# A change to a kernel

A Trainium2 kernel in Tile. Each change is traced through the code before it is run; then its result is given, and at the end why.

## The inputs

From the reference program:

~~~python
D_MODEL = 1024
BATCH = 1
SEQ = 256
DEPTH = 2
GRID_W = 64
CTX_LEN = 256
HEAD_DIM = 64
ROPE_BASE = 10000.0
Q_BLOCK = 128
NORM_EPS = 1e-6
LN_EPS = 1e-5
CONV_CH = D_MODEL // 2
CONV_WIDTH = 31
GQA_HEADS = (D_MODEL // 2) // HEAD_DIM
GQA_KV_HEADS = GQA_HEADS // 4
GQA_GROUP = GQA_HEADS // GQA_KV_HEADS
GQA_Q_W = GQA_HEADS * HEAD_DIM
GQA_KV_W = GQA_KV_HEADS * HEAD_DIM
EVEN_IN = 2 * CONV_CH + GQA_Q_W + 2 * GQA_KV_W
EVEN_MIX = CONV_CH + GQA_Q_W
DIFF_HEADS = D_MODEL // (2 * HEAD_DIM)
DIFF_V_DIM = 2 * HEAD_DIM
DIFF_QK_W = DIFF_HEADS * 2 * HEAD_DIM
ODD_IN = 3 * DIFF_QK_W
FFN_DIM = (7 * D_MODEL) // 2
N_EXPERTS = 8
TOP_K = 2
N_EVEN = (DEPTH + 1) // 2
N_ODD = DEPTH // 2
kernel_name = 'hybrid_conv_gqa_diffattn_moe_dit'
_drawn_inputs = setup_inputs
def setup_inputs(seed: int = 0) -> dict:
    key = jax.random.key(seed)
    ks = iter(jax.random.split(key, 32))
    f32 = jnp.float32
    D, F = D_MODEL, FFN_DIM
    def nrm(shape, scale):
        return jax.random.normal(next(ks), shape, f32) * scale
    def gain(shape):
        return 1.0 + nrm(shape, 0.02)
    return {
        'x': nrm((BATCH, SEQ, D), 1.0),
        'c': nrm((BATCH, D), 1.0),
        'ctx': nrm((BATCH, CTX_LEN, D), 1.0),
        'c_ctx': nrm((D,), 1.0),
        'ada_w': nrm((DEPTH, D, 6 * D), 0.5 * D ** -0.5),
        'ada_b': nrm((DEPTH, 6 * D), 0.02),
        'norm1_g': gain((DEPTH, D)),
        'norm2_g': gain((DEPTH, D)),
        'ev_w_in': nrm((N_EVEN, D, EVEN_IN), D ** -0.5),
        'ev_conv_w': nrm((N_EVEN, CONV_WIDTH, CONV_CH), CONV_WIDTH ** -0.5),
        'ev_ln_g': gain((N_EVEN, CONV_CH)),
        'ev_ln_b': nrm((N_EVEN, CONV_CH), 0.02),
        'ev_q_norm_g': gain((N_EVEN, HEAD_DIM)),
        'ev_k_norm_g': gain((N_EVEN, HEAD_DIM)),
        'ev_w_out': nrm((N_EVEN, EVEN_MIX, D), EVEN_MIX ** -0.5),
        'ev_ffn_wg': nrm((N_EVEN, D, F), D ** -0.5),
        'ev_ffn_wu': nrm((N_EVEN, D, F), D ** -0.5),
        'ev_ffn_wd': nrm((N_EVEN, F, D), F ** -0.5),
        'od_w_in': nrm((N_ODD, D, ODD_IN), D ** -0.5),
        'od_lam': nrm((N_ODD, 4, HEAD_DIM), 0.1),
        'od_subln_g': gain((N_ODD, DIFF_V_DIM)),
        'od_w_out': nrm((N_ODD, DIFF_HEADS * DIFF_V_DIM, D), (DIFF_HEADS * DIFF_V_DIM) ** -0.5),
        'od_router_w': nrm((N_ODD, D, N_EXPERTS), D ** -0.5),
        'od_moe_wg': nrm((N_ODD, N_EXPERTS, D, F), D ** -0.5),
        'od_moe_wu': nrm((N_ODD, N_EXPERTS, D, F), D ** -0.5),
        'od_moe_wd': nrm((N_ODD, N_EXPERTS, F, D), F ** -0.5),
        'final_norm_g': gain((D,)),
    }
def setup_inputs(seed=0):
    import zlib
    import numpy as np
    out = dict(_drawn_inputs(seed))
    spreads = {}
    factors = {'norm1_g': 5.401,
     'norm2_g': 3.923,
     'ev_ln_g': 8.0,
     'ev_ln_b': 8.0,
     'ev_q_norm_g': 8.0,
     'ev_k_norm_g': 8.0,
     'od_lam': 3.533,
     'od_subln_g': 8.0,
     'final_norm_g': 2.783}
    for name, (base, spread) in spreads.items():
        noise = np.random.default_rng([zlib.crc32(name.encode()), seed]).standard_normal(out[name].shape)
        drawn = base * np.exp(spread * noise) if base else spread * noise
        out[name] = __import__('jax').numpy.asarray(drawn.astype(out[name].dtype))
    for name, factor in factors.items():
        out[name] = (out[name] * factor).astype(out[name].dtype)
    return out
~~~

## The kernel

This version passes the check below. Parts that the changes do not touch are left out, as marked.

~~~python
import math
from contextlib import ExitStack
import numpy as np
import concourse.bass as bass
import concourse.tile as tile
from concourse import mybir
from concourse.masks import make_identity
F32 = mybir.dt.float32
F32R = mybir.dt.float32r
I32 = mybir.dt.int32
AF = mybir.ActivationFunctionType
OP = mybir.AluOpType
AX = mybir.AxisListType
D = 1024
F = 3584
NE = 8
LAM_INIT = 0.8 - 0.6 * float(np.exp(-0.3))
class Stream:
    def __init__(self, nc, pool, source, order, raw):
        self.nc, self.pool, self.source = nc, pool, source
        self.rawfree = list(raw)
        self.log = []
        self.order = order
        self.tiles, self.left, self.parts = {}, {}, {}
        self.free = [(f"whi{i}", f"wlo{i}") for i in range(4)]
        self.home = set(self.free)
        self.slot = {}
# ... lines 28 to 37 stand in the diff
    def more(self, tags):
        self.free += tags
        self.home |= set(tags)
    def fewer(self, tags):
        self.home -= set(tags)
        self.free = [t for t in self.free if t in self.home]
# ... lines 44 to 56 stand in the diff
            if len(t) > src.shape[1]:
                b = src.shape[2] // 2
                src = [src[:, i // 2:i // 2 + 1, i % 2 * b:i % 2 * b + b] for i in range(4)]
            else:
                n = src.shape[1] // len(t)
                src = [src[:, i * n:(i + 1) * n] for i in range(len(t))]
            for x, y in zip(t, src):
                self.nc.sync.dma_start(x.rearrange("p (a b) -> p a b", a=y.shape[1]), y)
        else:
            self.nc.sync.dma_start(t.rearrange("p (a b) -> p a b", a=src.shape[1]), src)
# ... lines 67 to 81 stand in the diff
    def raw(self, key):
        self.log.append(("n", key))
        if self.order is None and key not in self.tiles:
            self.load(key)
        assert key in self.tiles, key
        t = self.tiles[key]
        t = t if isinstance(t, tuple) else (t,)
        n = 4 // len(t)
        return [t[g // n][:, g % n * 512:g % n * 512 + 512] for g in range(4)]
    def split(self, key, half):
        assert key in self.tiles, key
        assert self.free, key
        t = self.tiles[key]
        if isinstance(t, tuple):
            n = len(t) // 2
            src = t[half * n:(half + 1) * n]
        else:
            src = [t[:, half * 1024:(half + 1) * 1024]]
        tags = self.free.pop(0)
        hi = self.pool.tile([128, 1024], F32R, name="whi", tag=tags[0], bufs=1)
        lo = self.pool.tile([128, 1024], F32R, name="wlo", tag=tags[1], bufs=1)
        n = 1024 // len(src)
        for i, x in enumerate(src):
            self.nc.scalar.copy(hi[:, i * n:(i + 1) * n], x)
        self.parts[key, half] = (hi, lo)
        self.slot[key, half] = tags
        self.pending.append((key, src, hi, lo))
    def low(self):
        while self.pending:
            key, src, hi, lo = self.pending.pop(0)
            n = 1024 // len(src)
            for i, x in enumerate(src):
                c = slice(i * n, i * n + n)
                self.nc.vector.tensor_tensor(lo[:, c], x, hi[:, c].bitcast(F32), op=OP.subtract)
            self.used(key)
    def step(self, n=1):
        if self.order is None:
# ... lines 119 to 121 left out
        while n > 0 and self.free and self.next_split < len(self.splits):
            key, half = self.splits[self.next_split]
            if key not in self.tiles or self.ticks - self.born[key] < self.lag:
                return
            self.split(key, half)
            self.next_split += 1
            n -= 1
    def get(self, key, half):
        self.log.append(("s", key, half))
        if self.order is None:
            if key not in self.tiles:
                self.load(key)
            self.split(key, half)
            self.low()
        else:
            while (key, half) not in self.parts:
                k = self.splits[self.next_split]
                if k[0] not in self.tiles:
                    self.low()
                self.split(*k)
                self.next_split += 1
        if any(r[2] is self.parts[key, half][0] for r in self.pending):
            self.low()
        return self.parts[key, half]
    def done(self, key, *halves):
        for h in halves:
            self.parts.pop((key, h))
            tags = self.slot.pop((key, h))
            if tags in self.home:
                self.free.append(tags)
def build(nc, tc, a, out, order, dbg=None, stop=None):
    ctx = ExitStack()
    pool = ctx.enter_context(tc.tile_pool(name="sb", bufs=1))
    psum = ctx.enter_context(tc.tile_pool(name="ps", bufs=1, space=bass.MemoryType.PSUM))
    ctx.enter_context(tc.manual_schedule())
    def T(shape, name, dt=F32, tag=None, bufs=1):
        return pool.tile(shape, dt, name=name, tag=tag or name, bufs=bufs)
    PB = {"mm": 4, "tr": 2, "av": 1, "ad": 1}
    def PS(tag, shape=None):
        t = psum.tile([128, 512], F32, name=tag, tag=tag, bufs=PB[tag])
        return t
    def W(name="w", n=512):
        t = pool.tile([128, 512], F32, name=name, tag="w", bufs=3)
        return t[:, :n]
    def SM(n, name="sm", dt=F32):
        return pool.tile([128, n], dt, name=name, tag=f"sm{n}_{dt}", bufs=12)
    dump = (lambda n, t: dbg(n, t)) if dbg else (lambda n, t: None)
    mm = nc.tensor.matmul
    def mm3(o, L, R, first, last):
        mm(o, L[0], R[0], start=first, stop=False)
        mm(o, L[0], R[1], start=False, stop=False)
        mm(o, L[1], R[0], start=False, stop=last)
    def parts(hi, lo, src):
        nc.scalar.copy(hi, src)
        nc.vector.tensor_tensor(lo, src, hi.bitcast(F32), op=OP.subtract)
# ... lines 177 to 208 left out
    ws = Stream(nc, pool, source, order, raws)
# ... lines 210 to 226 left out
    load_x(2)
    load_x(3)
    ws.start()
    ropc = T([128, 2, 2, 64], "ropc")
    cwn = T([31, 512], "cwn", tag="b4")
    gq = T([128, 64], "gq")
    gk = T([128, 64], "gk")
    rw = T([128, 8, 8], "rw")
    def bc(t, src, n):
        nc.scalar.dma_start(t, bass.AP(tensor=src.tensor, offset=src.offset, ap=[[0, 128], [1, n]]))
    def late_inputs():
        nc.scalar.dma_start(cwn, a["ev_conv_w"][0])
        nc.scalar.dma_start(ropc, a["rope"])
        bc(gq, a["ev_q_norm_g"], 64)
        bc(gk, a["ev_k_norm_g"], 64)
        nc.scalar.dma_start(cst, a["cst"])
        nc.scalar.dma_start(rw, a["od_router_w"][0].rearrange("(k p) n -> p k n", p=128))
    U = cst[:, 0:128]
    iota = cst[:, 128:256]
    rev = cst[:, 256:264]
# ... lines 247 to 252 stand in the diff
        nc.tensor.transpose(o, i, ident[:i.shape[0], :i.shape[0]])
    p = PS("tr")
    tr(p[:, 0:24], rows)
    tr(p[:, 128:256], prm)
    prmT = T([128, 128], "prmT")
    lnT = T([128, 8], "lnT")
    s32 = T([128, 8, 32], "s32")
    nc.vector.memset(s32, 0.0)
    sel = T([128, 2], "sel")
    nc.vector.tensor_reduce(sel, ident.rearrange("p (g s) -> p s g", g=4)[:, 0:2], op=OP.add, axis=AX.X)
    nc.scalar.activation(s32[:, :, 0:2].rearrange("p k s -> p s k"), p[:, 0:16].rearrange("p (s k) -> p s k", s=2), AF.Silu)
    nc.vector.tensor_copy(lnT, p[:, 16:24])
    nc.vector.tensor_copy(prmT, p[:, 128:256])
    mod = {}
    def ada_half(l, m, half, tag="ad", evac="ad"):
        if half == 0:
            mod[l, m] = T([128, 8, 2], f"mod{l}{m}")
        t = mod[l, m]
        ps = PS(tag)
        for kk in range(2):
            key = ("ada", l, m * 4 + half * 2 + kk)
            for i, x in enumerate(ws.raw(key)):
                mm(ps[32 * i:32 * i + 32], s32[:, kk * 4 + i, :], x, start=kk == 0, stop=kk == 1)
# ... lines 276 to 284 left out
        b0 = l * 48 + m * 8 + half * 4
        bias = prmT[:, b0:b0 + 4].unsqueeze(2).to_broadcast([128, 4, 2])
        nc.vector.tensor_tensor(t[:, half * 4:half * 4 + 4], ps[:, 0:8].rearrange("p (j s) -> p j s", j=4), bias, op=OP.add)
# ... lines 288 to 291 left out
    def run(g, n=10 ** 9):
        for _ in range(n):
            try:
                next(g)
# ... lines 296 to 298 left out
    def norm_cols(l, which):
        g = prmT[:, 96 + 16 * which + 8 * l:96 + 16 * which + 8 * l + 8].unsqueeze(2).to_broadcast([128, 8, 2])
        A = T([128, 8, 2], f"nA{l}{which}")
        nc.vector.scalar_tensor_tensor(A, mod[l, 1 + 3 * which], 1.0, g, op0=OP.add, op1=OP.mult)
# ... lines 303 to 312 left out
    def powm(src, n, scale, eps):
        v = SM(n, "v")
        nc.vector.tensor_scalar(v, src, scale, eps, op0=OP.mult, op1=OP.add)
# ... lines 316 to 330 left out
    def xn_tiles(n):
        c = [T([128, 2, 1024], "xnA", tag="cA")] + ([T([128, 2, 1024], "xnB", tag="cB")] if n > 2 else [])
        return [c[i // 2][:, i % 2, :] for i in range(n)]
    def norm_T(xn, AB, hi, lo, dst=None, tags=("mm",), ks=range(8)):
# ... lines 335 to 337 left out
        for k in ks:
# ... lines 339 to 341 left out
            h = W("h", n * 128) if dst is None else dst[:, k]
            if n == 2 and k % 2:
                nc.vector.tensor_scalar(h, p[:, 0:256], A[:, k, 0:1], B[:, k, 0:1], op0=OP.mult, op1=OP.add)
            else:
                nc.scalar.activation(h[:, 0:256], p[:, 0:256], AF.Identity, scale=A[:, k, 0:1], bias=B[:, k, 0:1])
            if n > 2:
                nc.vector.tensor_scalar(h[:, 256:512], p[:, 256:512], A[:, k, 1:2], B[:, k, 1:2], op0=OP.mult,
                                        op1=OP.add)
            if hi is not None:
                if prev is not None:
                    parts(hi[:, k - 1, :], lo[:, k - 1, :], prev)
                prev = h
            yield
        if hi is not None:
            parts(hi[:, ks[-1], :], lo[:, ks[-1], :], prev)
    def norm_into(xn, AB, h, use, ks=range(8)):
        for i, _ in enumerate(norm_T(xn, AB, *h, tags=("tr", "tr", "av"), ks=ks)):
# ... lines 359 to 363 left out
    def new_h(name):
        return (T([128, 8, 512], name + "hi", F32R, tag="hThi"), T([128, 8, 512], name + "lo", F32R, tag="hTlo"))
# ... lines 366 to 369 left out
    def scale_half(h):
        c = slice(h * 4, h * 4 + 4)
        gain = prmT[:, 96 + h * 4:100 + h * 4].unsqueeze(2).to_broadcast([128, 4, 2])
        nc.vector.scalar_tensor_tensor(A[:, c], mod[0, 1][:, c], 1.0, gain, op0=OP.add, op1=OP.mult)
    def ag_w(kind, jj):
        return [[t.rearrange("p (k n) -> p k n", k=4) for t in ws.get(("win", kind, jj), h)] for h in range(2)]
    def ag_mm(o, un, j, ks):
        for k in ks:
            mm3(o, [t[:, k % 4, (j % 2) * 128:(j % 2) * 128 + 128] for t in un[k // 4]], [t[:, k, :] for t in hT],
                k == 0, k == 7)
    spares = [("b0", "b1"), ("b2", "b3")]
# ... lines 381 to 390 left out
    def use(k, which=(0, 1)):
        if k % 4 == 0:
            for i, u in enumerate((una, ung)):
# ... lines 394 to 401 left out
    h1 = [ada_half(0, 1 - i, 1, t, t) for i, t in enumerate(("ad", "av"))]
    for k, _ in enumerate(norm_T(xn, AB, *hT, tags=("tr", "tr", "av"), ks=range(4))):
# ... lines 404 to 417 left out
    for k, _ in enumerate(norm_T(xn, AB, *hT, tags=("tr", "tr", "av"), ks=range(4, 8)), 4):
# ... lines 419 to 440 left out
    cacc = T([128, 4, 2, 256], "cacc", tag="cB")
    NP = 17
    cpool = {}
    ready = set()
    def conv_v():
        for j in range(4):
            while j not in ready:
# ... lines 448 to 450 left out
            for w in range(1, 31 - NP):
                nc.vector.scalar_tensor_tensor(cacc[:, j], ypad[:, j, :, w:w + 256], cw[:, j, w:w + 1], cacc[:, j],
                                               op0=OP.mult, op1=OP.add)
                yield
            while (j, "done") not in cpool:
                yield
            nc.vector.tensor_tensor(cacc[:, j], cacc[:, j], cpool[j].rearrange("p (s n) -> p s n", s=2), op=OP.add)
            cpool[j, "added"] = True
            yield
    def conv_p():
        todo = [(j, w) for j in range(4) for w in range(31 - NP, 31)]
        cps = T([128, 2, 512], "cps", tag="s4")
        prod = {}
        def product(i):
            j, w = todo[i]
            first = w == 31 - NP
            if first or i % 2:
                o = pool.tile([128, 512], F32, name="cp", tag="ptlo" if first else "pthi", bufs=2)
# ... lines 469 to 476 left out
        for i, (j, w) in enumerate(todo):
            while made < min(i + 3, len(todo)):
                j1, w1 = todo[made]
                if w1 == 31 - NP and (j1 not in ready or j1 >= 2 and (j1 - 2, "added") not in cpool):
                    if made > i:
                        break
# ... lines 483 to 486 left out
            if w > 31 - NP:
                nc.gpsimd.tensor_tensor(cpool[j], cpool[j], prod.pop(i), op=OP.add)
# ... lines 489 to 492 left out
    def conv_rest():
        while run(convg, 1):
# ... lines 495 to 497 left out
    def gated(j, pa, pg):
# ... lines 499 to 501 left out
        nc.vector.tensor_tensor(y, pa if pa is not None else y, sg.rearrange("p (s n) -> p s n", s=2), op=OP.mult)
        ready.add(j)
# ... lines 504 to 526 left out
    for i, g in enumerate((gq, gk)):
        for t in range(2):
            nc.gpsimd.tensor_tensor(CG[:, i, t], ropc[:, 0, t], g, op=OP.mult)
            gv = g.rearrange("p (x h i) -> p x h i", x=2, h=2)
            sv = ropc[:, 1, t].rearrange("p (x h i) -> p x h i", x=2, h=2)
# ... lines 532 to 534 left out
    def rope(o, x, cos, sin, nh, tmp):
# ... lines 536 to 544 left out
        nc.vector.tensor_tensor(o, o, tmp, op=OP.add)
# ... lines 546 to 548 left out
    un = [[t.rearrange("p (k n) -> p k n", k=4) for t in ws.get(("win", 3, 0), h)] for h in range(2)]
    def kv_proj(t):
        o = bkv[t // 2][:, (t % 2) * 256:(t % 2) * 256 + 256]
        for k in range(8):
            mm3(o, [x[:, k, t * 128:(t + 1) * 128] for x in hT], [x[:, k % 4, :] for x in un[k // 4]], k == 0, k == 7)
# ... lines 554 to 563 left out
    def kv_a(t):
        kv = bkv[t // 2][:, (t % 2) * 256:(t % 2) * 256 + 256]
        w = pool.tile([128, 512], F32, name="kw", tag="p", bufs=4)
        nc.scalar.activation(w[:, 0:128], kv[:, 0:128], AF.Square)
        ss = SM(2)
        nc.vector.tensor_reduce(ss, heads(w[:, 0:128]), op=OP.add, axis=AX.X)
        kst[t] = (kv, w, powm(ss, 2, 1.0 / 64, 1e-6))
        parts(vv[0][:, t], vv[1][:, t], kv[:, 128:256].rearrange("p (g d) -> p g d", g=2))
# ... lines 572 to 579 left out
    def kv_T(t):
# ... lines 581 to 584 left out
        return lambda: parts(kT[0][:, :, t * 128:t * 128 + 256], kT[1][:, :, t * 128:t * 128 + 256],
                             p.rearrange("p (j n) -> p j n", j=2))
    def q_proj(t):
        for k in range(8):
            mm3(bq[t], [x[:, k, t * 128:(t + 1) * 128] for x in hT], [x[:, k % 2, :] for x in un[k // 2]],
                k == 0, k == 7)
    def q_a(t):
# ... lines 592 to 594 left out
        nc.vector.tensor_reduce(ss, heads(sq), op=OP.add, axis=AX.X)
# ... lines 596 to 601 left out
    def q_T(t):
# ... lines 603 to 606 left out
        def evac():
            for g in range(2):
                parts(qT[0][g][:, :, t * 128:(t + 1) * 128], qT[1][g][:, :, t * 128:(t + 1) * 128],
# ... lines 610 to 629 left out
    un = [[t.rearrange("p (k n) -> p k n", k=2) for t in ws.get(("win", 2, i // 2), i % 2)] for i in range(4)]
# ... lines 631 to 655 left out
    for k in range(8):
        mm3(bq[3], [x[:, k, 384:512] for x in hT], [x[:, k % 2, :] for x in un[k // 2]], k == 0, k == 7)
# ... lines 658 to 676 left out
    def fill(n):
        while n > 0 and fillers:
# ... lines 679 to 688 left out
    def row_exp(sc, nm, sm=None):
        pt = pool.tile([128, 512], F32, name="p", tag="p", bufs=4)[:, :sc.shape[1]]
        sm = SM(1, "sum") if sm is None else sm
# ... lines 692 to 694 left out
    def ev_A(i):
# ... lines 696 to 701 left out
        mm3(sc, q, k, True, True)
# ... lines 703 to 715 left out
    def ev_parts(i):
# ... lines 717 to 721 left out
        parts(*st[i], p.rearrange("p (b n) -> p b n", n=128))
    def ev_D(i):
        t, h = units[i]
        hl = st.pop(i)
# ... lines 726 to 729 left out
        for b in range(nb):
            mm3(o, [x[:, b, :] for x in hl], [vv[q][:, 4 - nb + b] for q in range(2)], b == 0, b == nb - 1)
    def ev_E(t, g):
# ... lines 733 to 742 left out
        parts(*[x[:, 4 + 2 * g:6 + 2 * g, t * 128:(t + 1) * 128] for x in cat], p.rearrange("p (j n) -> p j n", j=2))
# ... lines 744 to 763 left out
    def conv_silu():
        for j in range(4):
# ... lines 766 to 770 left out
            parts(cat[0][:, j, :], cat[1][:, j, :], cs)
            yield
    ws.lag = 5
# ... lines 774 to 776 left out
    for i in range(n + 8):
# ... lines 778 to 785 left out
        if evs is not None:
# ... lines 787 to 817 left out
    ws.lag = 0
    sil = conv_silu()
    def residual(t, c0, c1, ps, g, eng=None):
        tmp = pool.tile([128, 512], F32, name="tmp", tag="p", bufs=4)
        nc.vector.tensor_tensor(tmp, ps, g[t // 2][:, c0:c1], op=OP.mult)
        (eng or nc.gpsimd).tensor_tensor(X[t][:, c0:c1], X[t][:, c0:c1], tmp, op=OP.add)
    extra = [("b4", "b6")]
# ... lines 825 to 834 left out
    def w_out(half_, kk, t, bank, un, first, last):
        for kt in range(2):
            k = kk * 2 + kt
            mm3(bank, [x[:, k, t * 128:(t + 1) * 128] for x in cat], [x[:, kt, :] for x in un],
# ... lines 839 to 842 left out
    for i, kk in enumerate((2, 3, 0, 1)):
        un = w_out_w(0, kk)
        for t in range(4):
            w_out(0, kk, t, bo[t], un, i == 0, i == 3)
# ... lines 847 to 857 left out
    for t in range(4):
        bank = PS("mm")
        for i, kk in enumerate((2, 3, 0, 1)):
# ... lines 861 to 878 left out
    def use(k):
        for j in range(2):
            mm3(first[j], [t[:, k % 4, j * 128:(j + 1) * 128] for t in un0[k // 4]], [t[:, k, :] for t in h2],
# ... lines 882 to 887 left out
    def ffn_chunk(c):
        b = {}
        hi = lo = None
        if c < 14:
            hi = pool.tile([128, 2, 512], F32R, name="hidhi", tag=f"b{c % 2}", bufs=1)
            lo = pool.tile([128, 2, 512], F32R, name="hidlo", tag=f"b{2 + c % 2}", bufs=1)
            hid[c] = (hi, lo)
            sg = {}
            for kind in ("fg", "fu"):
                lead = c == 0 and kind == "fg"
                if not lead:
                    un = [[t.rearrange("p (k n) -> p k n", k=4) for t in ws.get((kind, c), h)] for h in range(2)]
                for j in range(2):
                    p = first[j] if lead else PS("mm")
                    for k in range(0 if lead else 8):
                        mm3(p, [t[:, k % 4, j * 128:(j + 1) * 128] for t in un[k // 4]],
# ... lines 904 to 906 left out
                    if kind == "fg":
                        sg[j] = pool.tile([128, 512], F32, name="silu", tag=("pthi", "ptlo")[j], bufs=2)
                        nc.scalar.activation(sg[j], p, AF.Silu)
                    else:
                        nc.vector.tensor_tensor(sg[j], p, sg[j], op=OP.mult)
                        parts(hi[:, j, :], lo[:, j, :], sg[j])
# ... lines 913 to 917 left out
        if c >= 1:
            hl = hid.pop(c - 1)
            un = [ws.get(("fd", c - 1), h) for h in range(2)]
            i = 0
            for t in range(4):
                for o in range(2):
                    p = PS(("tr", "tr", "av")[i % 3])
                    for f in range(2):
                        mm3(p, [x[:, f, t * 128:(t + 1) * 128] for x in hl],
                            [x[:, o * 512:(o + 1) * 512] for x in un[f]], f == 0, f == 1)
# ... lines 928 to 955 left out
    turned = T([128, 2, 512], "turned", tag="s4")
    nlam = T([128, 1], "nlam")
    gl = T([128, 128], "gl")
    def lam():
# ... lines 960 to 968 left out
        nc.vector.tensor_reduce(lr, lt.rearrange("p (i n) -> p i n", i=2), op=OP.add, axis=AX.X)
# ... lines 970 to 972 left out
        nc.vector.tensor_scalar(nlam, nlam, -LAM_INIT, None, op0=OP.add)
# ... lines 974 to 976 left out
    def at(t, fn, frees=False):
        plan.setdefault(t, []).append((not frees, fn))
# ... lines 979 to 985 left out
    def rotate(g, w, t0, src, t):
        r = turned[:, nturn[0] % 2]
        nturn[0] += 1
        def first():
            if t0 == 0:
                tmp = W("rt")
                for i in range(2):
                    sl = slice(i * 256, i * 256 + 256)
                    rope(r[:, sl], src(i), ropc[:, 0, i], ropc[:, 1, i], 4, tmp[:, sl])
            else:
                nc.scalar.copy(r, src(None))
        hold = []
        def turn():
            p = PS("tr")
            hold.append(p)
# ... lines 1001 to 1003 left out
        def last():
            pv = hold[0].rearrange("p (h n) -> p h n", h=2)
            if w == 0:
                parts(*[x.rearrange("p (h n) -> p h n", h=2) for x in q1(g)], pv)
            else:
                parts(*[x[:, :, t0 * 128:t0 * 128 + 256] for x in k1[g]], pv)
# ... lines 1010 to 1019 left out
    def proj_mm(o, un, t, k):
        mm3(o, [x[:, k, t * 128:(t + 1) * 128] for x in h3], [x[:, k % 4, :] for x in un[k // 4]], k == 0, k == 7)
    def proj1(g, skip=False):
        for w, nt in ((0, 2), (1, 4), (2, 4)):
# ... lines 1024 to 1026 left out
            un = unk if lead else proj_w(g, w)
            for t in range(2 if lead else 0, nt):
                if t % 2 == 0:
                    b = PS("mm")
                for k in range(8):
                    proj_mm(b[:, (t % 2) * 256:(t % 2) * 256 + 256], un, t, k)
# ... lines 1033 to 1035 left out
                if t % 2 == 1:
                    if w == 2:
                        if t == 1:
                            v_tiles(g)
                        at(clock[0] + 1, lambda g=g, t0=t - 1, b=b: parts(
                            *[x[:, t0:t0 + 2, :] for x in v1[g]], b.rearrange("p (t n) -> p t n", t=2)), True)
                    else:
                        if w == 1 and t == 1:
                            k_tiles(g)
                        rotate(g, w, t - 1, lambda i, b=b: b if i is None else b[:, i * 256:i * 256 + 256],
# ... lines 1046 to 1049 left out
    def od_A(J):
        g, h, t = units1[J]
        st1[J] = []
        for c in range(2):
            rs = slice(c * 64, c * 64 + 64)
            sc = PS("mm")
            mm3(sc, [x[rs, h * 256 + t * 128:h * 256 + t * 128 + 128] for x in q1(g)], [x[rs, h, :] for x in k1[g]],
                True, True)
            st1[J].append(sc)
# ... lines 1059 to 1061 left out
    def od_B(J):
# ... lines 1063 to 1067 left out
        nc.gpsimd.tensor_scalar(p0, p0, r[:, 0:1], 0.0, op0=OP.mult, op1=OP.add)
        st1[J] = (p0, p1, r)
    def od_B2(J):
        p0, p1, r = st1[J]
        nc.vector.scalar_tensor_tensor(p0, p1, r[:, 1:2], p0, op0=OP.mult, op1=OP.add)
# ... lines 1073 to 1078 left out
    def od_parts(J):
        hl = [pool.tile([128, 512], F32R, name="pt", tag=n, bufs=2) for n in ("pthi", "ptlo")]
        parts(*hl, st1[J])
        st1[J] = hl
    ob = {}
    def od_D(J):
        g, h, t = units1[J]
        hl = st1.pop(J)
# ... lines 1087 to 1089 left out
        for b in range(4):
            mm3(o, [x[:, b * 128:(b + 1) * 128] for x in hl], [x[:, b, h * 128:(h + 1) * 128] for x in v1[g]],
                b == 0, b == 3)
    def od_norm(g):
# ... lines 1094 to 1096 left out
        nc.vector.tensor_reduce(ss, sq.rearrange("p (j n) -> p j n", j=4), op=OP.add, axis=AX.X)
# ... lines 1098 to 1108 left out
    def od_out(g):
        h0 = g * 2
        parts(och[h0 // 4][:, h0 % 4:h0 % 4 + 2, :], ocl[:, h0:h0 + 2, :], ob["t"].rearrange("p (h n) -> p h n", h=2))
    def plan_att(g, t0, offs):
        for j in range(4):
            J, s = 4 * g + j, t0 + offs[j]
            for d, f in enumerate((od_A, od_exp, od_B, od_B2, od_C, od_parts, od_D)):
                at(s + d, lambda f=f, J=J: f(J), f in (od_exp, od_parts))
        for d, f in enumerate((od_norm, od_gain, od_turn, od_out)):
# ... lines 1118 to 1127 left out
    ocl = T([128, 8, 256], "ocl", F32R, tag="cB")
# ... lines 1129 to 1135 left out
    for g in range(4):
        pg = proj1(g, g == 0)
        while run(pg, 1):
            beat()
            if 1 <= clock[0] <= 3:
                run(lm, 1)
            if clock[0] % 2:
                fill(1)
    rawx = T([128, 2, 2048], "rawx", tag="hTlo")
    nc.gpsimd.memset(rawx[:, 0, 0:1], 0.0)
    ws.more_raw([rawx[:, i] for i in range(2)])
    gate = [T([128, 1024], "gate2b", tag="b0")]
    gg = gates(1, 2, 1, gate)
    bo = {}
    def w_out1(half_, i, ts, un=None):
        un = un or w_out1_w(half_, i)
        for t in ts:
            for kt in range(2):
                k = i * 2 + kt
                mm3(bo[half_, t], [och[k // 4][:, k % 4, t * 128:(t + 1) * 128], ocl[:, k, t * 128:(t + 1) * 128]],
                    [x[:, kt, :] for x in un], k == 0, k == 7)
    def w_out1_w(half_, i):
        return [t.rearrange("p (k n) -> p k n", k=2) for t in ws.get(("wout", 1, half_, i // 2), i % 2)]
    def w_done(half_, i):
        ws.done(("wout", 1, half_, i // 2), i % 2)
# ... lines 1161 to 1171 stand in the diff
        if clock[0] == 40:
            spare("b4", "b5")
# ... lines 1174 to 1180 stand in the diff
            run(gg, 1)
        if clock[0] in (42, 44, 46):
            w_out1(0, clock[0] // 2 - 21, range(2))
            w_done(0, clock[0] // 2 - 21)
        if clock[0] in (49, 50, 51):
# ... lines 1186 to 1192 stand in the diff
    w_out1(0, 3, range(2))
    w_done(0, 3)
    xn = xn_tiles(2)
    rr = rms_rows(range(2), xn)
    un = w_out1_w(1, 3)
    for t in range(2):
        w_out1(1, 3, (t,), un)
        residual(t, 0, 512, bo[0, t], g)
    w_done(1, 3)
    for t in range(2):
        residual(t, 512, 1024, bo[1, t], g, nc.vector)
        run(rr, 1)
    for t in range(2):
        dump(f"x3_{t}", X[t])
    if stop == "mix1":
        ctx.close()
        return ws
    AB = norm_cols(1, 1)
# ... lines 1211 to 1217 stand in the diff
    ht = T([128, 8, 256], "ht", tag="cB")
    for _ in norm_T(xn, AB, None, None, ht):
        pass
    for t in range(2):
        for k in range(8):
            mm(lg[:, t * 8:t * 8 + 8], ht[:, k, t * 128:(t + 1) * 128], rw[:, k, :], start=k == 0, stop=k == 7)
    run(a15[0], 1)
    run(a15[1], 1)
    nhl = T([128, 2, 2, 1024], "nhl", F32R, tag="hThi")
    for t in range(2):
        nc.scalar.copy(nhl[:, 0, t], xn[t])
    L = lg[:, 0:16].rearrange("p (t e) -> p t e", t=2)
    ones = T([128, 128], "ones")
    nc.vector.memset(ones, 1.0)
    revb = rev.unsqueeze(1).to_broadcast([128, 2, 8])
    def best(src, n):
        v = T([128, 2], f"v{n}")
        nc.vector.tensor_reduce(v, src, op=OP.max, axis=AX.X)
        e = T([128, 2, 8], f"eq{n}")
        nc.vector.tensor_tensor(e, src, v.unsqueeze(2).to_broadcast([128, 2, 8]), op=OP.is_equal)
        nc.vector.tensor_tensor(e, e, revb, op=OP.mult)
        m = T([128, 2], f"mr{n}")
        nc.vector.tensor_reduce(m, e, op=OP.max, axis=AX.X)
        nc.vector.tensor_tensor(e, revb, m.unsqueeze(2).to_broadcast([128, 2, 8]), op=OP.is_equal)
        return v, e
    v1, o1 = best(L, 1)
    L2 = T([128, 2, 8], "L2")
    nc.vector.scalar_tensor_tensor(L2, o1, -3.0e38, L, op0=OP.mult, op1=OP.add)
    v2, o2 = best(L2, 2)
    mask = T([128, 2, 8], "mask")
    nc.vector.tensor_tensor(mask, o1, o2, op=OP.add)
    for t in range(2):
        nc.gpsimd.tensor_tensor(nhl[:, 1, t], xn[t], nhl[:, 0, t].bitcast(F32), op=OP.subtract)
    pp = PS("av")
    mm(pp[:, 0:16], U, mask.rearrange("p t e -> p (t e)"), start=True, stop=False)
    mm(pp[:, 8:16], ones, mask[:, 0], start=False, stop=True)
    pos = T([128, 2, 8], "pos")
    nc.vector.tensor_copy(pos, pp[:, 0:16].rearrange("p (t e) -> p t e", t=2))
    ya = [T([128, 1024], f"ya{t}", tag=f"x{2 + t}") for t in range(2)]
    hFp = T([128, 2, 2, 512], "hF", F32R, tag="cB")
    def one_hot(poscol, maskcol, tag):
        S = T([128, 2, 128], "S", F32R, tag=tag)
        for t in range(2):
            nc.vector.tensor_scalar(S[:, t], iota, poscol(t), maskcol(t), op0=OP.is_equal, op1=OP.mult)
        return S
    def back(S, PT):
        p = PS("tr")
        for t in range(2):
            tr(p[:, t * 128:(t + 1) * 128], S[:, t].bitcast(F32))
        nc.vector.tensor_copy(PT, p[:, 0:256])
    def rows_of(S, q, hh):
        p = PS("tr")
        for k in range(4):
            o = p[:, k * 128:(k + 1) * 128]
            sl = slice((q * 4 + k) * 128, (q * 4 + k) * 128 + 128)
            for i, x in enumerate((nhl[:, 0], nhl[:, 1])):
                for t in range(2):
                    mm(o, x[:, t, sl], S[:, t], start=i == 0 and t == 0, stop=i == 1 and t == 1)
        for k in range(4):
            kk = q * 4 + k
            nc.scalar.activation(hh[:, k], p[:, k * 128:(k + 1) * 128], AF.Identity, scale=AB[0][:, kk, 0:1],
                                 bias=AB[1][:, kk, 0:1])
    xg, PTs = {}, {}
    PTb = T([128, 2, 256], "PTb", F32R, tag="b7")
    def gather(e):
        S = one_hot(lambda t: pos[:, t, e:e + 1], lambda t: mask[:, t, e:e + 1], ("CG", "SG")[e % 2])
        hi = T([128, 8, 128], "xghi", F32R, tag=f"b{e % 2}")
        lo = T([128, 8, 128], "xglo", F32R, tag=f"b{2 + e % 2}")
        yield
        for q in range(2):
            hh = W("hg").rearrange("p (k n) -> p k n", k=4)
            rows_of(S, q, hh)
            yield
            parts(hi[:, q * 4:q * 4 + 4], lo[:, q * 4:q * 4 + 4], hh)
        xg[e] = (hi, lo)
        yield
        PTs[e] = PTb[:, e % 2]
        back(S, PTs[e])
        yield
    steps = [(e, c) for e in range(NE) for c in range(7)]
    hF, outp, acc = {}, {}, {}
    def moe_up(i, between):
        e, c = steps[i]
        b = []
        for kind in ("g", "u"):
            p = PS("mm")
            b.append(p)
            for q in range(4):
                un = [t.rearrange("p (k n) -> p k n", k=2) for t in ws.get((kind, e, c, q // 2), q % 2)]
                for kt in range(2):
                    k = q * 2 + kt
                    mm3(p, [x[:, k, :] for x in xg[e]], [x[:, kt, :] for x in un], k == 0, k == 7)
                ws.done((kind, e, c, q // 2), q % 2)
                ws.step()
            if kind == "g":
                between()
                side()
        sg = W("sg2")
        nc.scalar.activation(sg, b[0], AF.Silu)
        nc.vector.tensor_tensor(sg, b[1], sg, op=OP.mult)
        side()
        return sg
    def moe_t(i, sg):
        p = PS("tr")
        for f in range(4):
            tr(p[:, f * 128:(f + 1) * 128], sg[:, f * 128:(f + 1) * 128])
        hl = [hFp[:, i % 2, q] for q in range(2)]
        parts(hl[0], hl[1], p)
        hF[i] = hl
    def moe_down(i, fs=range(4)):
        e, c = steps[i]
        if c == 0 and 0 in fs:
            acc[e] = (PS("av"), PS("ad"))
        hl = hF[i]
        for f in fs:
            un = ws.get(("d", e, c, f // 2), f % 2)
            for o in range(2):
                mm3(acc[e][o], [x[:, f * 128:(f + 1) * 128] for x in hl], [x[:, o * 512:(o + 1) * 512] for x in un],
                    c == 0 and f == 0, c == 6 and f == 3)
            ws.done(("d", e, c, f // 2), f % 2)
            ws.step()
            if f == 1:
                side()
        if c == 6 and 3 in fs:
            hi = T([128, 1024], "ohi", F32R, tag="b4")
            lo = T([128, 1024], "olo", F32R, tag="b5")
            for o in range(2):
                parts(hi[:, o * 512:(o + 1) * 512], lo[:, o * 512:(o + 1) * 512], acc[e][o])
            outp[e] = (hi, lo)
    def combine(hl, PT, col, first):
        for t in range(2):
            for o in range(2):
                p = PS("tr")
                for q in range(2):
                    mm(p, PT[:, t * 128:(t + 1) * 128], hl[q][:, o * 512:(o + 1) * 512], start=q == 0, stop=q == 1)
                y = ya[t][:, o * 512:(o + 1) * 512]
                if first:
                    nc.vector.tensor_scalar(y, p, col(t), None, op0=OP.mult)
                else:
                    nc.vector.scalar_tensor_tensor(y, p, col(t), y, op0=OP.mult, op1=OP.add)
                yield
    gate5, fgain = [None], []
    def base():
        fgain.append(T([128, 1024], "fgain", tag="s4"))
        nc.gpsimd.memset(fgain[0][:, 0:1], 0.0)
        bc(fgain[0], a["final_norm_g"], 1024)
        gate5[0] = T([128, 1024], "gate5b", tag="b6")
        yield from gates(1, 5, 1, gate5)
        for t in range(2):
            dump(f"ya_{t}", ya[t])
            nc.gpsimd.tensor_tensor(ya[t], ya[t], gate5[0], op=OP.mult)
            nc.gpsimd.tensor_tensor(X[t], X[t], ya[t], op=OP.add)
    def add_to_x(hl, PT, col):
        for t in range(2):
            for o in range(2):
                p = PS("tr")
                for q in range(2):
                    mm(p, PT[:, t * 128:(t + 1) * 128], hl[q][:, o * 512:(o + 1) * 512], start=q == 0, stop=q == 1)
                c = slice(o * 512, o * 512 + 512)
                tmp = W("last")
                nc.vector.scalar_tensor_tensor(tmp, p, col(t), gate5[0][:, c], op0=OP.mult, op1=OP.mult)
                nc.vector.tensor_tensor(X[t][:, c], X[t][:, c], tmp, op=OP.add)
                yield
    first = gather(0)
    run(first, 1)
    e2 = T([128, 2], "e2")
    nc.vector.tensor_tensor(e2, v2, v1, op=OP.subtract)
    nc.scalar.activation(e2, e2, AF.Exp)
    w1 = T([128, 2], "w1")
    nc.vector.tensor_scalar(w1, e2, 1.0, None, op0=OP.add)
    nc.vector.reciprocal(w1, w1)
    nc.vector.tensor_tensor(e2, e2, w1, op=OP.mult)
    comb = T([128, 2, 8], "comb")
    ctmp = T([128, 2, 8], "ctmp")
    nc.vector.tensor_tensor(comb, o1, w1.unsqueeze(2).to_broadcast([128, 2, 8]), op=OP.mult)
    nc.vector.tensor_tensor(ctmp, o2, e2.unsqueeze(2).to_broadcast([128, 2, 8]), op=OP.mult)
    nc.vector.tensor_tensor(comb, comb, ctmp, op=OP.add)
    dump("comb", comb)
    dump("pos", pos)
    run(first, 3)
    rawc = T([128, 2048], "rawc", tag="cA")
    nc.gpsimd.memset(rawc[:, 0:1], 0.0)
    ws.more_raw([rawc])
    ws.step(4)
    cint = T([128, 1], "cint", I32)
    def count():
        pp = PS("tr")
        for t in range(2):
            mm(pp[:, 0:8], ones, mask[:, t], start=t == 0, stop=t == 1)
        cmax = T([128, 1], "cmax")
        nc.vector.tensor_reduce(cmax, pp[:, 0:8], op=OP.max, axis=AX.X)
        nc.vector.tensor_copy(cint, cmax)
        yield
    jobs = [a15[1], a15[0], first, count()]
    def side():
        while jobs and not run(jobs[0], 1):
            jobs.pop(0)
    n = len(steps)
    sgs = {}
    for i in range(n):
        e, c = steps[i]
        if c == 1 and e > 0:
# ... lines 1420 to 1425 stand in the diff
        if i == n - 1:
            moe_down(i - 1, range(2))
            moe_t(i, sgs.pop(i))
            moe_down(i - 1, range(2, 4))
            moe_down(i)
        elif i:
            moe_down(i - 1)
    e = NE - 1
    run(add_to_x(outp.pop(e), PTs.pop(e), lambda t: comb[:, t, e:e + 1]))
    def final():
        rs = []
        for t in range(2):
            ss = SM(1, "fss")
            nc.scalar.activation(ya[t], X[t], AF.Square, accum_out=ss)
            rs.append(powm(ss, 1, 1.0 / D, 1e-6))
        for t in range(2):
            nc.vector.scalar_tensor_tensor(ya[t], X[t], rs[t], fgain[0], op0=OP.mult, op1=OP.mult)
            nc.sync.dma_start(out[0, t * 128:(t + 1) * 128], ya[t])
    final()
    cnt = nc.values_load(cint[0:1, 0:1], min_val=0, max_val=256)
    ecol = T([128, 1], "ecol")
    nc.vector.memset(ecol, 0.0)
    with tc.If(cnt > 128):
        with tc.For_i(0, NE, 1) as ei:
            oh = T([128, 8], "oh")
            nc.vector.tensor_scalar(oh, iota8, ecol, None, op0=OP.is_equal)
            cols = {}
            for nm, src in (("pos", pos), ("mask", mask), ("comb", comb)):
                x = T([128, 2, 8], "x_" + nm, tag="L2")
                nc.vector.tensor_tensor(x, src, oh.unsqueeze(1).to_broadcast([128, 2, 8]), op=OP.mult)
                y = T([128, 2], "y_" + nm)
                nc.vector.tensor_reduce(y, x, op=OP.add, axis=AX.X)
                cols[nm] = y
            nc.vector.tensor_scalar(cols["pos"], cols["pos"], -128.0, None, op0=OP.add)
            S = one_hot(lambda t: cols["pos"][:, t:t + 1], lambda t: cols["mask"][:, t:t + 1], "CG")
            PT = PTb[:, 0]
            back(S, PT)
            hh = T([128, 8, 128], "hg2", tag="b0")
            for q in range(2):
                rows_of(S, q, hh[:, q * 4:q * 4 + 4])
            ac = (PS("av"), PS("ad"))
            def wsrc(name, r0, r1, c0, c1):
                w = a[name][0]
                return w[bass.ds(ei, 1), r0:r1, c0:c1].rearrange("o (k p) n -> p (o k) n", p=128)
            rot = [0]
            def rawt(name, r0, r1, c0, c1):
                s = wsrc(name, r0, r1, c0, c1)
                t = raws[rot[0] % 5]
                rot[0] += 1
                v = t.rearrange("p (k n) -> p k n", k=s.shape[1])
                nc.sync.dma_start(v, s)
                return v
            for c in range(7):
                b = []
                for nm in ("od_moe_wg", "od_moe_wu"):
                    p = PS("mm")
                    b.append(p)
                    for q in range(2):
                        w = rawt(nm, q * 512, q * 512 + 512, c * 512, c * 512 + 512)
                        for k in range(4):
# ... lines 1486 to 1501 left out
            hi = T([128, 1024], "ohi", F32R, tag="b4")
            lo = T([128, 1024], "olo", F32R, tag="b5")
            for o in range(2):
                parts(hi[:, o * 512:(o + 1) * 512], lo[:, o * 512:(o + 1) * 512], ac[o])
            run(add_to_x((hi, lo), PT, lambda t: cols["comb"][:, t:t + 1]))
            nc.vector.tensor_scalar(ecol, ecol, 1.0, None, op0=OP.add)
# ... lines 1508 to 1535 left out
        ws = build(nc, tc, aps, out, order, (lambda n, t: dbg(nc, n, t)) if dbg else None, stop)
# ... lines 1537 to 1545 left out
~~~

## The check

Each version is built for the chip and then run in the instruction-level simulator with its race detector on. The run must end, and the outputs must be finite and agree with the reference within bounds. A version can fail by a data race, a semaphore race, a deadlock, NaN or inf, wrong values, a read of memory that it has not written, or a refusal by the build. The simulator fills memory that was never written with NaN and refuses most reads of bytes that still belong to an earlier tile. Tile gives a tile its slot at its first write; tiles of one tag take their slots in the order in which the code first writes them, while other ready work may be reordered; a deadlock over slots is found when the kernel is built. The race detector takes semaphore waits and drains, with what follows from them, as order. Queue order serves between TensorE's matmuls and transposes, except in the row-tile case below; on another engine it does not order a compute instruction's write after an earlier compute instruction's read, whatever the distance. It also counts as data races, when nothing orders them, two engines on one PSUM bank and 32-partition quadrant, reads included; two matmuls from different row tiles of one tiling mode into one bank and quadrant; and two Pool instructions in which different Q7 cores both read or both write the same 16 partitions, the cores being counted from each operand's start partition. A wait on an engine's compute instruction covers its earlier compute instructions. Most reads of SBUF or PSUM bytes last written under another tensor's name are refused, padding included.

## Change 1, to the kernel above

~~~diff
--- before.py
+++ after.py
@@ -28,10 +28,12 @@
         self.pending = []
         self.ticks = self.lag = 0
         self.born = {}
+        self.single, self.hold = set(), []
         if order is not None:
             self.dmas = list(dict.fromkeys(r[1] for r in order))
             self.splits = [r[1:] for r in order if r[0] == "s"]
-            self.next_dma = self.next_split = 0
+            self.count = self.next_split = 0
+            self.late = next((i for i, k in enumerate(self.dmas) if k[0] == "g"), 0) + 9
     def start(self, n=10 ** 9):
         if self.order is not None:
             self.pump(n)
@@ -44,13 +46,19 @@
     def more_raw(self, slots):
         self.rawfree += slots
         self.start()
-    def once(self, pair):
+    def once(self, pair, keep):
         if self.order is not None:
-            self.rawfree.append(tuple(pair))
+            t = tuple(pair)
+            self.rawfree.append(t)
+            if not keep:
+                self.single.add(id(t))
+                self.hold.append(t)
             self.start()
+            return t
+    def retire(self, t):
+        self.rawfree = [x for x in self.rawfree if x is not t]
+        self.single.add(id(t))
     def load(self, key):
-        if not self.rawfree:
-            return False
         t = self.rawfree.pop(0)
         src = self.source(key)
         if isinstance(t, tuple):
@@ -67,15 +75,16 @@
         self.tiles[key] = t
         self.born[key] = self.ticks
         self.left[key] = 2
-        return True
     def pump(self, n=10 ** 9):
-        while self.next_dma < min(len(self.dmas), n):
-            if not self.load(self.dmas[self.next_dma]):
-                break
-            self.next_dma += 1
+        while self.rawfree and self.count < min(len(self.dmas), n):
+            self.rawfree.sort(key=lambda t: id(t) in self.single)
+            late = id(self.rawfree[0]) in self.single
+            key = next(k for i, k in enumerate(self.dmas) if k not in self.born and (not late or i >= self.late))
+            self.count += 1
+            self.load(key)
     def used(self, key, n=1):
         self.left[key] -= n
-        if self.left[key] == 0 and not isinstance(self.tiles[key], tuple):
+        if self.left[key] == 0 and id(self.tiles[key]) not in self.single:
             self.rawfree.append(self.tiles[key])
         if self.order is not None:
             self.pump()
@@ -247,6 +256,7 @@
     iota8 = cst[:, 264:272]
     ident = T([128, 128], "ident")
     make_identity(nc, ident)
+    dummy = T([128, 1536], "dummy"); nc.gpsimd.memset(dummy, 0.0)
     mhalf = T([128, 16], "mhalf")
     nc.vector.memset(mhalf, -0.5)
     def tr(o, i):
@@ -1161,11 +1171,11 @@
         ws.step()
     for t in range(2):
         bo[0, t] = PS("mm")
-    def spare(*tags, bufs=1):
+    def spare(*tags, bufs=1, keep=False):
         pair = [T([128, 2048 // len(tags)], "spare", tag=t, bufs=bufs) for t in tags]
         for t in pair:
             nc.gpsimd.memset(t[:, 0:1], 0.0)
-        ws.once(pair)
+        return ws.once(pair, keep)
     while plan:
         beat()
         fill(1)
@@ -1174,7 +1184,7 @@
         if clock[0] == 43:
             spare("b1", "b3")
         if clock[0] == 49:
-            spare("b6", "s4")
+            until = spare("b6", "s4", keep=True)
             for t in range(2):
                 bo[1, t] = PS("mm")
         if clock[0] in (43, 45):
@@ -1186,7 +1196,7 @@
             w_out1(1, clock[0] - 49, range(2))
             w_done(1, clock[0] - 49)
     run(gg)
-    spare("pthi", "pthi", "ptlo", "ptlo", bufs=2)
+    spare("pthi", "pthi", "ptlo", "ptlo", bufs=2, keep=True)
     for i in range(2):
         dump(f"och{i}", och[i].bitcast(F32))
     g = gate
@@ -1211,7 +1221,7 @@
     run(rr)
     fill(10 ** 6)
     spare("x2", "x3")
-    spare("p", "p", "p", "p", bufs=4)
+    spare("p", "p", "p", "p", bufs=4, keep=True)
     a15 = [ada_half(1, 5, i, "mm", "tr") for i in range(2)]
     run(a15[0], 1)
     lg = PS("av")
@@ -1420,6 +1430,8 @@
             jobs.append(combine(outp.pop(e - 1), PTs.pop(e - 1), lambda t, e=e: comb[:, t, e - 1:e], e == 1))
         if c == 3 and e + 1 < NE:
             jobs.append(gather(e + 1))
+        if c == 0 and e == NE - 1:
+            ws.retire(until)
         if c == 3 and e == NE - 1:
             jobs.append(base())
         sgs[i] = moe_up(i, lambda: moe_t(i - 1, sgs.pop(i - 1)) if i else None)
~~~

### Trace

1. The diff, hunk by hunk.
- `__init__`: adds `single`, `hold`, `count`, and `late` = index of the first `"g"` key plus 9.
- `once(pair, keep)`: marks the tuple single unless `keep`; new `retire`; `load` loses its empty-list guard.
- `pump`: sorts reusable slots first and picks a key by `late`; `used` now returns any slot not in `single` to `rawfree`, tuples included.
- New SBUF tile `dummy`, `[128, 1536]` fp32, own tag, memset on GpSimd after `make_identity`.
- `spare` gains `keep`; kept groups are (`b6`,`s4`), (`pthi`×2,`ptlo`×2), (`p`×4).
- `ws.retire(until)` at `c == 0`, `e == 7`.

2. Space. `dummy` adds 1536 × 4 = 6144 bytes per partition. The Trainium skill page "SBUF — State Buffer" gives about 208 KiB usable, taken as 212992 bytes. Tags from the printed lines, in KiB:
- `whi0..3`, `wlo0..3`: 8 × 4 = 32.
- `hThi`, `hTlo`: `[128, 8, 512]` at 4 bytes, 16 each = 32.
- `cA`, `cB`: 8 each = 16.
- `b0`..`b6`: 4 each = 28; `b7` (`PTb`, 512 elements): at least 2.
- `s4`: 4.
- `w` 3 × 2, `p` 4 × 2, `pthi` and `ptlo` 2 × 2 each: 22.
- `x2`, `x3` 4 each, and `X[0]`, `X[1]` of 1024 columns: 16.
- `raws[rot[0] % 5]`: five slots of 2048 fp32 (`raw` cuts 4 × 512) = 40. Their allocation is left out.
- `CG`, `SG` 1 each; `ropc` 1; `s32` 1: 4.

The subtotal is 196 KiB = 200704 bytes.

3. Small tiles in bytes: `cst` 272 × 4 = 1088; `ident`, `prmT`, `gl`, `ones` 512 each = 2048; `gq`, `gk`, `rw` 256 each = 768; `mhalf` 64; up to twelve `mod` tiles at 64 = 768; four `nA` tiles 256; `eq1`, `eq2`, `L2`, `mask`, `pos`, `comb`, `ctmp` 64 each = 448; about fifteen tiles padded to 32 bytes = 480; `SM` tags 1, 2 and likely 4, 8 at 12 × 32 = 384 each = 1536. Sum: 7456. The running total is 208160 bytes, leaving 212992 − 208160 = 4832 bytes before the change.

With `dummy`: 208160 + 6144 = 214304, which is 1312 bytes over. Tiles in left-out lines (`rows`, `prm`, `ypad`, `kT`, `qT`, `vv`, `cat`, `cw`) can only add or share a tag. The sum rests on `raws` and `X[0..1]` having tags of their own. Nothing printed suggests otherwise: `raws` are live from `ws.start()` to the `tc.If` body, and `X[0..1]` live to `final()`. The heavy reuse of dead tags as raw slots fits a nearly full pool. A tag keeps its own slots, so the short life of `dummy` frees nothing. The margin is thin, but the printed shapes point to an overflow.

4. Is the memset itself legal? GpSimd memset to an SBUF fp32 tile is allowed, and nothing reads `dummy`. Its Pool neighbour may be `make_identity`, whose body is not printed. The two touch different tiles, so they share no bytes, and both tiles start at partition 0, so the same Q7 core likely serves each 16 partitions in both.

5. Can `load` pop an empty list? In `pump`, `while self.rawfree and ...` guards it. In the recording pass (`order is None`), `get` loads, splits and calls `low()`, so `used` returns the slot after two halves as before. `once` returns None there, and `retire(None)` filters nothing. The old code would have failed `assert key in self.tiles` on an empty list, so the passing version shows it never empties.

6. Can `next(...)` in `pump` run dry? `count < len(dmas)` means some key is unborn. With a single slot at the head, a key of index ≥ `late` is needed. Singles appear from clock 40 on, when almost all of the 8 × 7 × 6 = 336 expert keys are unborn. After `retire`, `until` is removed from `rawfree` and `used` never re-adds it. The generator therefore always finds a key.

7. Does the late rule starve an in-order key? The three singles (`b4`,`b5`), (`b1`,`b3`), (`x2`,`x3`) take indices `late`, `late+1`, `late+2`. The order of keys is g0 g1 u0 u1 (step 0), g0 g1 u0 u1 (step 1), d0 d1 (step 0). So `late` falls near the down weights of step 0. Earlier keys go to five raws, two `rawx` slots and the kept groups. In `get`, a missing key calls `self.low()`, which frees and pumps before `self.split`. That is enough in steady state.

8. Slot cycles for the singles.
- `gather(0)` writes `xghi` in `b0` and `xglo` in `b2`, which are not spares.
- `gather(1)`, queued at `c == 3`, needs `b1` and `b3`; their key, about the eleventh, is split by step 1 or 2.
- `ohi` and `olo` (`b4`, `b5`) are written at the end of expert 0.
- `ya` (`x2`, `x3`) is first written in `combine` at e = 1, c = 1.

Every reader of the old tile precedes the new write in program order, so no cycle forms.

9. Kept groups: is any of their tags allocated again? `p` is used by `residual`, whose last calls precede `spare("p", ...)`, and `add_to_x` uses `W`. `pthi` and `ptlo` are last taken in `od_parts` and `ffn_chunk`, before `run(gg)`. Lines 1486 to 1501 are left out. `s4` and `b6` are retaken in `base()` by `fgain` and `gate5b`, queued at e = 7, c = 3. `retire` runs three steps (18 keys) earlier. With about 5 + 2 + 1 + 3 = 11 slots, the key held in `until` is at most about 11 ahead and is split before c = 3. Then `id(...) not in self.single` fails, so no further load lands there.

10. Refill of a kept tuple. Each new `dma_start` writes the same tile objects after the `scalar.copy` and `tensor_tensor` reads. `used` fires only after `lo` is emitted for both halves (`left` 2 → 0), and Tile adds the write-after-read wait on those tiles. Each DMA covers a whole member (2 × 1024 or 4 × 512 elements), so no unwritten byte is read. `hold` keeps single tuples alive so that their ids are not reused, and `until` stays referenced by name.

11. Weighing. The streaming changes close at `ws.retire(until)` and at the `single` test in `used`; the riskiest of them is the reuse of `s4` and `b6`. The first fault to be met is space: 214304 bytes against about 212992, found at build time and on every schedule. The doubt is that the margin is about 1.3 KiB, the limit is approximate, and some allocations are left out. The forecast is a refusal by the build for lack of SBUF.

Verdict before the run: the build refuses it (chance of passing: 36 in 100).

### Result

The version was refused by the build.

~~~text
ValueError: Not enough space for pool "sb" with 213.15625 kb per partition, max_allocated=0 in MemoryType.SB. There was 207.8740234375 kb per partition left
  Pool allocated at kernel.py:163
  line 1554, in kernel: _, order = make(arrays, None)
  line 1548, in make: ws = build(nc, tc, aps, out, order, (lambda n, t: dbg(nc, n, t)) if dbg else None, stop)
  line 1521, in build: ctx.close()
~~~

## Trying a fix

Step 3 found this fault: pool "sb" needs 213.15625 KiB against 207.8740234375 left. The added tile `dummy` takes 1536 × 4 bytes, 6 KiB; without it the need is 207.15625 KiB. Nothing reads `dummy`, so the repair drops its line and leaves the streaming changes whole.

~~~diff
--- before.py
+++ after.py
@@ -257,5 +257,4 @@
     ident = T([128, 128], "ident")
     make_identity(nc, ident)
-    dummy = T([128, 1536], "dummy"); nc.gpsimd.memset(dummy, 0.0)
     mhalf = T([128, 16], "mhalf")
     nc.vector.memset(mhalf, -0.5)
~~~

Without `dummy` the pool fits with 0.71875 KiB to spare, and no printed line names the tile. The refusal came in the recording pass, so the new order of loads has not yet been built. Its risk is a slot cycle where `b1` and `b3` or `s4` and `b6` are taken again. The three late keys are split before step 3 of expert 0, and `retire` leaves 18 keys for about 11 slots, so a pass is likely. Chance of passing: 87 in 100.

The patched version passed the check.

The run confirms that the pool fits without `dummy` and that the streaming hunks left in place pass the check together, none of them alone; the patched version was not run on a chip. The patch cures the fault and gives up only a tile that no printed line reads. The forecast's "0.71875 KiB to spare" is really 207.8740234375 − 207.15625 = 0.7177734375 KiB. Its key counts rest partly on left-out yields of `ada_half`.

## Why change 1 failed

The rule is that all tags of pool `sb`, each times its `bufs`, must fit together in the space left per partition. `T` passes `tag=tag or name`, so `dummy` has slots of its own whether or not anything reads it. Before the change, 735 bytes were free. The Trainium skill page "SBUF — State Buffer" gives about 208 KiB usable, 129 bytes above what was left here.

On a chip. The build refuses this version, so no program exists and nothing reaches a chip.

The trace in hindsight. Step 3 decided it: `dummy` adds 6144 bytes under its own tag. Its totals were low. "Leaving 212992 − 208160 = 4832 bytes" is really 212863 − 212128 = 735, and "1312 bytes over" is really 5409. Steps 3 and 11 doubted a thin margin; the message settles that, and left-out tiles likely hold the missing 3968 bytes. Steps 2 and 3 rested on left-out allocations of `raws` and `X`, and on left-out calls of `SM` for which tags it has.

Step 10 is false as worded in "`used` fires only after `lo` is emitted for both halves": `low()` calls `used` once per half, and only the return of the slot waits for `left` to reach 0.

The patched version keeps every streaming hunk and passed, so the forecasts of steps 5 to 10 that no fault lies there hold for the check. The run does not prove their counts of keys and slots.

To carry over. When a change adds an SBUF tile under a new tag to a pool, multiply out its bytes per partition, times its `bufs`, and add them to the sum of all tags times their `bufs`. Compare that with about 208 KiB, less whatever else holds SBUF at the same time, counting the tile even if nothing reads it.
